# A change to a kernel

A Trainium2 kernel in Tile. Each change is traced through the code before it is run; then its result is given, and at the end why.

## The inputs

From the reference program:

~~~python
D_MODEL = 1024
BATCH = 1
SEQ = 512
DEPTH = 1
HEAD_DIM = 64
ROPE_THETA = 10000.0
RMS_EPS = 1e-6
NEG_INF = -1e30
Q_BLOCK = 64
A_HEADS = 8
IDX_HEADS = 8
IDX_DIM = 32
DSA_TOPK_MAX = 256
B_HEADS = 8
B_KV_HEADS = 2
B_GROUP = B_HEADS // B_KV_HEADS
CMP_LEN = 32
CMP_STRIDE = 16
CMP_HIDDEN = 128
SLC_LEN = 64
SLC_TOPN = 16
WINDOW = 512
N_GROUPS = 4
EXPERTS_PER_GROUP = 8
N_EXPERTS = N_GROUPS * EXPERTS_PER_GROUP
TOP_K_INNER = 2
D_EXPERT = 256
MOE_BLOCK = 256
IN_SPLITS = (A_HEADS * HEAD_DIM, HEAD_DIM, HEAD_DIM, IDX_HEADS * IDX_DIM, IDX_DIM, IDX_HEADS,
             B_HEADS * HEAD_DIM, 6 * B_KV_HEADS * HEAD_DIM, 3 * B_HEADS, D_MODEL, D_MODEL)
IN_WIDTH = sum(IN_SPLITS)
SPLIT_POINTS = tuple(int(v) for v in np.cumsum(IN_SPLITS)[:-1])
DEPTH_2 = 2
MIX_WIDTH = D_MODEL
ATT_WIDTH = MIX_WIDTH // 2
FOURIER_WIDTH = MIX_WIDTH - ATT_WIDTH
N_HEADS = 8
HEAD_DIM_2 = ATT_WIDTH // (2 * N_HEADS)
V_HEAD_DIM = 2 * HEAD_DIM_2
N_FGROUPS = 4
Q_BLOCK_2 = 128
def setup_inputs(seed=0):
    out = dict(first_inputs(seed))
    for name, value in second_inputs(seed + 1).items():
        if name != "x":
            out[name + "_2"] = value
    return out
def setup_inputs(seed=0):
    import zlib
    import numpy as np
    out = dict(_drawn_inputs(seed))
    spreads = {}
    factors = {'pe_k': 8.0,
     'b_group': 8.0,
     'b_expert': 8.0,
     'norm_final': 2.699,
     'ln_in_g_2': 5.126,
     'ln_in_b_2': 3.022,
     'subln_g_2': 38.45,
     'b_f_2': 34.529,
     'ln1_g_2': 3.953,
     'ln1_b_2': 3.587,
     'ln2_g_2': 3.871,
     'ln2_b_2': 10.131}
    for name, (base, spread) in spreads.items():
        noise = np.random.default_rng([zlib.crc32(name.encode()), seed]).standard_normal(out[name].shape)
        drawn = base * np.exp(spread * noise) if base else spread * noise
        out[name] = jnp.asarray(drawn.astype(out[name].dtype))
    for name, factor in factors.items():
        out[name] = (out[name] * factor).astype(out[name].dtype)
    return out
~~~

## The kernel

This version passes the check below. Parts that the changes do not touch are left out, as marked.

~~~python
import math
from contextlib import ExitStack
import numpy as np
import concourse.bass as bass
import concourse.tile as tile
from concourse import mybir
import concourse._compat as _compat
def _warn_once_fixed(msg, *args, **kwargs):
    kwargs.pop("level", None)
_compat.warn_once_per_call_stack = _warn_once_fixed
_compat.log.warn_once_per_call_stack = _warn_once_fixed
try:
# ... lines 13 to 25 left out
D = 1024
NT = 4
KT = 8
# ... lines 29 to 88 left out
class Kernel:
    def __init__(self, ctx, tc, I):
        self.ctx, self.tc, self.nc, self.I = ctx, tc, tc.nc, I
# ... lines 92 to 96 left out
        self.hd = self.dr.tile([T, D], F32, name="hd", bufs=1)
# ... lines 98 to 127 left out
    def weave(self, chain, fill, ratio):
        live, owed, held = True, 0.0, False
        def step():
            nonlocal live, owed, held
            try:
                rest = next(fill)
                held = rest == "hold"
                if rest and not held:
                    owed -= rest
# ... lines 137 to 169 left out
    def flush(self, tiles=NT):
# ... lines 171 to 201 left out
    def pool(self, name, bufs=1, side="right", gap=0):
# ... lines 203 to 210 left out
    def wtile(self, src, kn, cols):
        raw, hi, lo = (self.wbuf(n, [128, kn, cols]) for n in "rhl")
        self.nc.sync.dma_start(raw, src)
# ... lines 214 to 219 left out
        for i in range(0, kn, kn // n):
            a = slice(i, i + kn // n)
            self.split(hi[:, a], lo[:, a], raw[:, a], hi_eng=eng and (self.nc.vector, None)[TUNE["hv"]], lo_eng=eng)
# ... lines 223 to 279 left out
    def gemmM(self, w2d, xh, xl, korder, sink, head=None, late=8):
        kt = len(korder)
        for c in range(2):
# ... lines 283 to 301 left out
            rest = []
            while done < kt:
                n = min(2, kt - done)
                rest.append((unit(done, n), done))
                done += n
            for t in range(NT):
                for (u, ks), base in rest:
# ... lines 309 to 330 left out
    def to_T(self, x, hh, hl, t):
        nc = self.nc
        for f in range(0, KT, 4):
# ... lines 334 to 340 left out
    def first_norm(self, hT, b1, ix):
        nc, I = self.nc, self.I
        xs = [b1.tile([128, 2, D], F32, tag=n, name="x") for n in ("vraw", "vhi")]
        gj = ix.tile([128, 3, D], F32, tag="QI", name="gj")
        def load(t):
            nc.sync.dma_start(xs[t // 2][:, t % 2], I["x"][0, t * 128:(t + 1) * 128])
        def norm(t):
            x = xs[t // 2][:, t % 2]
            with self.tc.high_priority():
                ss = ix.tile([128, 1], F32, tag="rn_s", name="rn_s", bufs=2)
                nc.scalar.activation(gj[:, 1 + t % 2], x, AF.Square, accum_out=ss)
                rs = self.rstd(ix, ss, 1.0 / D, 1e-6, t == 1)
                nc.vector.scalar_tensor_tensor(x, x, rs, gj[:, 0], op0=OP.mult, op1=OP.mult)
            return lambda: self.to_T(x, hT[0], hT[1], t)
        def rest():
# ... lines 356 to 359 left out
        nc.sync.dma_start(gj[:, 0], I["norm_mix"].to_broadcast([128, D]))
# ... lines 361 to 363 left out
        return rest
    def rope_tables(self, rt):
        nc, I = self.nc, self.I
# ... lines 367 to 373 left out
        for n in range(2):
# ... lines 375 to 380 left out
            rest = 2.0 * math.pi
            for step in (1 / 32, 2.0 ** -21, 0):
                c1 = math.floor(rest / step) * step if step else rest
                rest -= c1
# ... lines 385 to 392 left out
    def mixer1(self, hT):
        nc, I = self.nc, self.I
# ... lines 395 to 402 left out
        rest = self.first_norm(hT, b1, ix)
# ... lines 404 to 462 left out
        def pair_tiles(c0, dim, key):
            got = []
            def load():
                hi = [self.wbuf("h", [128, KT, 128]) for _ in range(2)]
                lo = [self.wbuf("l", [128, KT, 128]) for _ in range(2)]
                for k in range(0, KT, 4):
                    raw = self.wbuf("r", [128, 4, 256])
                    nc.sync.dma_start(raw, w[k * 128:(k + 4) * 128, c0:c0 + 256].rearrange("(k p) n -> p k n", p=128))
                    for f in range(2):
                        r = raw.rearrange("p k (h f d) -> p k h f d", f=2, d=dim // 2)[:, :, :, f]
# ... lines 473 to 503 left out
        kraw = b1.tile([128, KT, 352], F32, tag="kraw", name="kraw")
        def k_tiles():
# ... lines 506 to 508 left out
            rest()
            out = []
            for f in range(2):
                hi, lo = (self.wbuf(n, [128, KT, 128]) for n in "hl")
# ... lines 513 to 515 left out
            hi, lo = (self.wbuf(n, [128, KT, 128]) for n in "hl")
# ... lines 517 to 540 left out
        def proj_tok():
            raw = b1.tile([128, KT, 352], F32, name="vraw")
            hi = b1.tile([128, KT, 352], F32R, name="vhi")
            lo = b1.tile([128, KT, 352], F32R, tag="kraw", name="vlo")
            wv = w.rearrange("(k p) n -> p k n", p=128)
            for c, n, m in ((0, "va", 64), (64, "v_slc", 128), (192, "v_win", 128), (320, "wi", 8), (328, "gb", 24)):
                a = slice(c, c + m)
                nc.sync.dma_start(raw[:, :, a], wv[:, :, W_IN[n]:W_IN[n] + m])
                self.split(hi[:, :, a], lo[:, :, a], raw[:, :, a])
            for t in range(NT):
                ps = self.bank()
                a = slice(t * 128, (t + 1) * 128)
                for k in range(KT):
                    self.mm3(ps[:, :352], hh[:, k, a], hl[:, k, a], hi[:, k], lo[:, k], k == 0, k == KT - 1)
# ... lines 555 to 570 left out
        def compress():
# ... lines 572 to 595 left out
            for which in "kv":
# ... lines 597 to 599 left out
                for c in range(0, 16, 8):
                    raw = self.wbuf("r", [128, 8, 128])
                    hl1 = cp.tile([128, 8, 2, 128], F32R, tag="w1", name="w1", bufs=2)
                    nc.sync.dma_start(raw, w1[:, c:c + 8])
                    self.split(hl1[:, :, 0], hl1[:, :, 1], raw)
# ... lines 605 to 713 left out
    def attend1(self, hT, DR, B, top_k, rt):
        nc, I = self.nc, self.I
# ... lines 716 to 718 left out
        tiles, rows, out, bias_of, bias = {}, {}, {}, {}, []
# ... lines 720 to 734 left out
        def sums(kind, i, nm, z):
# ... lines 736 to 741 left out
            if kind != "D":
# ... lines 743 to 747 left out
        def q_part(kind, i):
            n = {"D": "qa", "S": "qr", "W": "qr", "C": "qn"}[kind]
# ... lines 750 to 756 left out
            yield ({"D": "qa"}.get(kind, "qb")), 4.0
# ... lines 758 to 762 left out
            if kind == "C":
# ... lines 764 to 772 left out
                nc.vector.tensor_reduce(nm, s, axis=AX.X, op=OP.max, negate=True)
                nc.vector.tensor_add(s, s, nm[:, :, None].to_broadcast([128, 8, 32]))
                def tail():
                    nc.scalar.activation(s, s, AF.Exp)
                    nc.vector.tensor_reduce(z, s, axis=AX.X, op=OP.add)
                    self.after(TUNE["qt2"], lambda: sums(kind, i, nm, z))
                self.after(TUNE["qt1"], tail)
            else:
                if kind == "D" and i:
                    yield ("mask", i), 1.0
                for h in range(8):
                    v = {"D": 0, "S": 1 + h // 4, "W": 3 + h // 4}[kind]
# ... lines 785 to 787 left out
                    if kind == "D" and i:
# ... lines 789 to 791 left out
                    nc.vector.tensor_reduce(nm[:, h:h + 1], ps[:, :wd], axis=AX.X, op=OP.max, negate=True)
# ... lines 793 to 809 left out
        def k_part(kind, i):
# ... lines 811 to 813 left out
            for g in range(2):
# ... lines 815 to 817 left out
                v = {"D": 0, "S": 1 + g, "W": 3 + g, "C": g}[kind]
                nj = 1 if kind == "C" else i + 1
                def pv(j, ph, pl, po=out[g], g=g, v=v):
# ... lines 821 to 831 left out
                    d = DR["oa" if kind == "D" else "ob"]
                    nc.sync.dma_start(d[g * 256:(g + 1) * 256, i * 128:(i + 1) * 128].rearrange("(a p) t -> p a t", p=128), o)
                    made[kind == "D"] += 1
                for j in range(nj):
# ... lines 836 to 841 left out
                    else:
# ... lines 843 to 845 left out
                        if kind == "D" and i:
# ... lines 847 to 883 left out
        def units():
            us = [(k, i) for i in TUNE["o1"] for k in "SWC"] + [("D", i) for i in TUNE["o2"]]
            for n in range(len(us) + 2):
                if n < len(us):
                    if us[n][0] == "D" and us[n][1]:
# ... lines 889 to 905 left out
        def end():
# ... lines 907 to 910 left out
            self.acc = [None] * KT
            for q in range(0, KT, 2):
# ... lines 913 to 927 left out
    def merge(self, DR):
        nc, I, tc = self.nc, self.I, self.tc
# ... lines 930 to 936 left out
        mh, ml = (mp.tile([128, KT, T], F32R, name=n) for n in ("mh", "ml"))
# ... lines 938 to 942 left out
        for k in range(0, 4, 2):
            a = slice(k, k + 2)
            raw = self.wbuf("r", [128, 2, T])
            nc.sync.dma_start(raw, DR["oa"].rearrange("(k p) t -> p k t", p=128)[:, a])
            hi, lo = both[:, 0, a], both[:, 1, a]
            self.split(hi, lo, raw)
            oa += [(hi[:, i], lo[:, i]) for i in range(2)]
        m = [None] * KT
        for q in range(0, KT, 2):
# ... lines 952 to 957 left out
        r = xp.tile([128, NT, D], F32, name="r")
        for t in range(NT):
            nc.sync.dma_start(r[:, t], I["x"][0, t * 128:(t + 1) * 128])
        self.H2 = H2h, H2l = [self.h2.tile([128, NT, D], F32R, tag=n, name=n) for n in ("H2h", "H2l")]
# ... lines 962 to 974 left out
        def sink(t, c, ps):
            with tc.high_priority():
# ... lines 977 to 980 left out
                if c:
                    v = rp.tile([128, 1], F32, tag="rs_v", name="rs_v", bufs=2)
                    rs[t] = rp.tile([128, 1], F32, tag="rs_r", name="rs_r", bufs=NT)
                    nc.vector.tensor_scalar(v, ss[:, t, 0:1], ss[:, t, 1:2], D * 1e-6, op0=OP.add, op1=OP.add)
# ... lines 985 to 1000 left out
        self.gemmM(I["w_out"][0], lambda k, a: mh[:, k, a], lambda k, a: ml[:, k, a], list(range(KT)), sink, late=TUNE["lw"])
        self.drain()
        R.held = []
# ... lines 1004 to 1011 left out
        R.held, R.half = None, halves[NT - 1]
# ... lines 1013 to 1031 left out
        I = self.I
# ... lines 1033 to 1055 left out
    def router_weights(self):
        nc, I = self.nc, self.I
        self.tp, self.tclose = self.pool("rt", side="left")
        self.wr = raw = self.tp.tile([128, KT, 36], F32, name="wr")
        gw = self.tp.tile([128, KT], F32, name="gw")
        nc.gpsimd.dma_start(gw, I["norm_ffn"][0].rearrange("(k p) -> p k", p=128))
        self.rbias = self.tp.tile([128, 36], F32, name="bias")
        for src, b, a, n in (("w_group", "b_group", 0, 4), ("w_expert", "b_expert", 4, 32)):
            nc.gpsimd.dma_start(raw[:, :, a:a + n], I[src][0].rearrange("(k p) n -> p k n", p=128))
# ... lines 1065 to 1067 left out
        self.after(TUNE["rs"], lambda: nc.vector.scalar_tensor_tensor(
            raw, raw, 32.0, gw[:, :, None].to_broadcast([128, KT, 36]), op0=OP.mult, op1=OP.mult))
    def router(self):
        nc, I, mp, rp = self.nc, self.I, self.mp, self.tp
        names = (f"x{i}" for i in range(1000))
        tl = lambda *s: rp.tile([128, *s], F32, name=next(names))
        wr, bias, tri = self.wr, self.rbias, self.tri
# ... lines 1075 to 1086 left out
        before = rp.tile([128, NT + 1, 32], F32R, name="before")
# ... lines 1088 to 1117 left out
        def choose(t, ac, rs):
# ... lines 1119 to 1123 left out
            nc.vector.tensor_reduce(gm, lt, axis=AX.X, op=OP.max)
            nc.vector.scalar_tensor_tensor(eq, lt, gm, i4, op0=OP.is_equal, op1=OP.mult)
            nc.vector.tensor_reduce(at, eq, axis=AX.X, op=OP.min)
# ... lines 1127 to 1140 left out
        def places(t):
# ... lines 1142 to 1146 left out
            with self.tc.high_priority():
# ... lines 1148 to 1151 left out
                nc.vector.tensor_reduce(self.pos[:, :, t], prod, axis=AX.X, op=OP.add)
                self.first_rows(t)
            nc.scalar.activation(rows[:, t], p, AF.Copy)
        def rest():
# ... lines 1156 to 1160 left out
            with self.tc.issue_after(self.gate):
                z = tl(NT)
                nc.scalar.activation(ge, ge, AF.Exp)
                nc.vector.tensor_reduce(z, ge, axis=AX.X, op=OP.add)
# ... lines 1165 to 1173 left out
        def blocks():
# ... lines 1175 to 1178 left out
            nc.vector.tensor_reduce(nb, ex.rearrange("p k e -> p e k"), axis=AX.X, op=OP.add)
# ... lines 1180 to 1196 left out
            nc.vector.tensor_reduce(self.pos2, prod2, axis=AX.X, op=OP.add)
# ... lines 1198 to 1222 left out
        R.logits, R.rest, R.close = logits, rest, self.tclose
# ... lines 1224 to 1232 left out
    def experts(self, R):
        nc, I, tc = self.nc, self.I, self.tc
# ... lines 1235 to 1245 left out
        def scaled(X, ps, u, ns, both=False):
            for i in range(2):
                x, p, g = X[:, 2 * u + i], ps[:, i * ns:(i + 1) * ns], self.gx[:, u, i:i + 1]
# ... lines 1249 to 1252 left out
        def gather(S, ns, X):
            for kt in range(0, KT, 2):
# ... lines 1255 to 1260 left out
                scaled(X, ps, kt // 2, ns)
# ... lines 1262 to 1265 left out
                for t in range(NT):
                    self.mm(ps[:m, q * 6:q * 6 + 6], S[:, t, q * m:(q + 1) * m], V[:, t], t == 0, t == NT - 1)
            s = ms.tile([128, np_, 6], F32, tag="si", name="si")[:m]
            w = ms.tile([128, 6, np_], F32, tag="sw", name="sw", bufs=3)[:m]
            idx = ms.tile([128, np_], I32, tag="ix", name="ix", bufs=3)[:m]
            nc.vector.tensor_copy(s, ps[:m, :6 * np_].rearrange("p (q n) -> p q n", n=6))
            nc.vector.tensor_tensor(w[:, 1], s[:, :, 5], eh, op=OP.is_equal)
            nc.vector.tensor_scalar(w[:, 2], w[:, 1], -1.0, 1.0, op0=OP.mult, op1=OP.add)
            nc.vector.tensor_add(w[:, 3:5].rearrange("p a q -> p q a"), s[:, :, 1:5:2], s[:, :, 2:5:2])
            nc.vector.tensor_mul(w[:, 3:5], w[:, 1:3], w[:, 3:5])
            nc.vector.tensor_add(w[:, 0], w[:, 3], w[:, 4])
            nc.vector.tensor_scalar(w[:, 1], s[:, :, 0], 0.0, 4095.0, op0=OP.is_equal, op1=OP.mult)
            nc.vector.scalar_tensor_tensor(w[:, 1], s[:, :, 0], -1.0, w[:, 1], op0=OP.add, op1=OP.add)
            nc.vector.tensor_copy(idx, w[:, 1])
            return w[:, 0], idx
        def up(X, n, unit):
            ps = self.bank()
            for u in range(4):
                ws = [unit("u", u) for _ in range(n)]
                for i in range(2):
                    for e, (w, _) in enumerate(ws):
                        r = slice(e * 64, e * 64 + 64)
                        self.mm(ps[r], X[:, 2 * u + i, r], w[:, i * 512:(i + 1) * 512], u == 0 and i == 0,
                                u == 3 and i == 1)
                for _, free in ws:
                    free()
            return ps
        def mid(ps, w, m):
            s = wp.tile([128, 256], F32, tag="s", name="s")[:m]
            nc.scalar.activation(s, ps[:m, :256], AF.Silu)
            nc.vector.scalar_tensor_tensor(s, ps[:m, 256:], w, s, op0=OP.mult, op1=OP.mult)
            return s
        def turn(s, m):
            ps = self.bank()
            f = s.rearrange("s (q i) -> s i q", i=2)
            for i in range(2):
                nc.tensor.transpose(ps[:, i * m:(i + 1) * m], f[:, i], self.ident[:m, :m])
            A = wp.tile([128, 2, 128], F32, tag="A", name="A")[:, :, :m]
            nc.scalar.activation(A, ps[:, :2 * m].rearrange("p (i s) -> p i s", i=2), AF.Copy)
            return A
        def down(A, n, unit, out):
            ps = [self.bank() for _ in range(2)]
            for i in range(2):
                ws = [unit("d", i) for _ in range(n)]
                for c in range(2):
                    for e, (w, _) in enumerate(ws):
                        r = slice(e * 64, e * 64 + 64)
                        self.mm(ps[c][r], A[:, i, r], w[:, c * 512:(c + 1) * 512], i == 0, i == 1)
                for _, free in ws:
                    free()
            for c in range(2):
                out(c, ps[c])
        def to_rows(Y, m):
            def out(c, ps):
                y = Y[:m, c * 512:(c + 1) * 512]
                if c:
                    nc.vector.tensor_copy(y, ps[:m])
                else:
                    nc.scalar.activation(y, ps[:m], AF.Copy)
            return out
        def scatter(Y, idx, m):
            self.last = nc.gpsimd.indirect_dma_start(out=self.hd, out_offset=bass.IndirectOffsetOnAxis(ap=idx, axis=0),
                                         in_=Y[:m], in_offset=None, bounds_check=T - 1, oob_is_err=False,
                                         compute_op=OP.add)
        def chunk(c):
            S = self.S
            if c:
                pos = ms.tile([128, 2, NT], F32, tag="pc", name="pc")
                nc.vector.tensor_scalar(pos, self.pos, -256.0 * c, None, op0=OP.add)
                S = choose(pos, 256)
            yield
            X = wp.tile([128, KT, 256], F32, tag="X", name="X")
            if c:
                yield from gather(S, 256, X)
            else:
                for u in range(4):
                    scaled(X, R.banks[u], u, 256, True)
            got[c] = X, S
            if c:
                info(c)
# ... lines 1346 to 1352 stand in the diff
            n = nc.values_load(self.nblk[0:1, 0:1], min_val=0, max_val=16)
            with tc.For_i(0, n, 1):
                le = wp.tile([128, 32], F32, tag="le", name="le")
                eb = wp.tile([128, 1], F32, tag="eb", name="eb")
                nc.vector.tensor_scalar(le, self.cum, blk, None, op0=OP.is_le)
                nc.vector.tensor_reduce(eb, le, axis=AX.X, op=OP.add)
                nc.vector.tensor_copy(eid, eb[0:1])
                e = nc.values_load(eid[0:1, 0:1], engines=[mybir.EngineType.SP], min_val=0, max_val=31)
                off = wp.tile([128, 1], F32, tag="off", name="off")
                nc.vector.tensor_scalar(off, blk, 64.0, None, op0=OP.mult)
                pos = ms.tile([128, 2, NT], F32, tag="pc", name="pc")
                nc.vector.tensor_scalar(pos, self.pos2, off, None, op0=OP.subtract)
                S = choose(pos, 64)
                w, idx = slot_info(S, eb[:64], 1, 64)
# ... lines 1367 to 1373 stand in the diff
                down(A, 1, unit, to_rows(Y, 64))
                scatter(Y, idx, 64)
                nc.vector.tensor_scalar(blk, blk, 1.0, None, op0=OP.add)
        unit = lambda kind, k: self.next_unit()
        got = {}
        first = chunk(0)
        next(first)
        wp, wclose = self.pool("mw", 2, gap=72)
        self.run(first)
        R.rest()
        R.close()
        def xr(all=0):
            x = self.wx.tile([128, 2, 512], F32R, tag="xr", name="Yr", bufs=self.MB[0])
            return x if all else x[:, 0]
        def halves(out):
            def f(c, ps):
                out.append((xr(), xr()))
                self.split(*out[c], ps)
            return f
        prev = None
        Y14, Y15 = [], []
        for p in range(17):
            c = p // 2
            if p % 2 == 0:
                nxt = chunk(c + 1) if c + 1 < 8 else iter(())
            if p < 16:
                X = got[c][0][:, :, p % 2 * 128:p % 2 * 128 + 128]
                if p % 2 == 0:
                    next(nxt, None)
                ps = up(X, 2, unit)
                if not p:
# ... lines 1405 to 1411 stand in the diff
            if p == 16:
                break
            next(nxt, None)
            next(nxt, None)
            if prev:
                if p < 15:
                    Y = wp.tile([128, D], F32, tag="Y", name="Y", bufs=1)
                    down(A, 2, unit, to_rows(Y, 128))
                    scatter(Y, prev[1], 128)
                else:
                    back = self.to_tokens(got[7][1], xr(1).rearrange("p k n -> p (k n)"))
                    down(A, 2, unit, halves(Y14))
            if p % 2:
                self.run(nxt)
            prev = s, idx[:, p % 2:p % 2 + 1]
        hd = self.hd.rearrange("(t p) d -> p t d", p=128)
        x1 = self.h2.tile([128, NT, D], F32, tag="H2h", name="x1")
        for t in range(NT):
            nc.sync.dma_start(x1[:, t], hd[:, t])
        rows = []
        for n, src in (("h", "norm_final"), ("l", "ln_in_g_2"), ("h", "ln_in_b_2")):
            row = self.w.tile([128, D], F32, tag="w" + n, name="row", bufs=self.WB[n])
            nc.sync.dma_start(row, I[src].rearrange("(o n) -> o n", o=1).to_broadcast([128, D]))
            rows.append(row)
        down(A, 2, unit, halves(Y15))
        wclose()
        wyclose()
        msclose()
        nh = self.new_hT()
        p, close = self.pool("fo", 2, side="left")
        sums = [[self.bank() for _ in range(2)] for _ in range(NT)]
        for t in range(NT):
            for ps, ya, yb in zip(sums[t], Y14, Y15):
                for i, y in enumerate((*ya, *yb)):
                    self.mm(ps, back[:, t, i // 2], y, i == 0, False)
            for c, ps in enumerate(sums[t]):
                self.mm(ps, self.ident, x1[:, t, c * 512:(c + 1) * 512], False, True)
        self.wxclose()
        self.mclose()
        self.h2close()
        return self.first_out(nh, sums, rows, p, close)
    def to_tokens(self, S, back):
        nc = self.nc
        back = back.rearrange("p (t a n) -> p t a n", t=NT, a=2)
        for a in range(2):
            ps = self.bank()
            for t in range(NT):
                nc.tensor.transpose(ps[:, t * 128:(t + 1) * 128], S.bitcast(F32)[:, t, a * 128:(a + 1) * 128],
                                    self.ident)
            nc.scalar.activation(back[:, :, a], ps.rearrange("p (t n) -> p t n", t=NT), AF.Copy)
        return back
    def first_out(self, nh, xs, rows, p, close):
        nc = self.nc
        gf, g, b = rows
        nc.vector.tensor_scalar(g, g, 32.0, None, op0=OP.mult)
        for t, ps in enumerate(xs):
            a = slice(t * 128, (t + 1) * 128)
            x = p.tile([128, D], F32, name="x", bufs=NT)
            u = p.tile([128, D], F32, name="u", bufs=2)
            j = p.tile([128, D], F32, name="j", bufs=1)
            ss, mm = (p.tile([128, 2], F32, tag=n, name=n) for n in ("ss", "mm"))
            q, m, vs = (p.tile([128, 1], F32, tag=n, name=n) for n in ("q", "m", "vs"))
            for c in range(2):
                cs = slice(c * 512, (c + 1) * 512)
                nc.vector.scalar_tensor_tensor(u[:, cs], ps[c], 1.0, gf[:, cs], op0=OP.mult, op1=OP.mult,
                                               accum_out=mm[:, c:c + 1])
                nc.scalar.activation(j[:, cs], ps[c], AF.Square, accum_out=ss[:, c:c + 1])
            nc.vector.tensor_scalar(m, mm[:, 0:1], mm[:, 1:2], -1.0 / D, op0=OP.add, op1=OP.mult)
            nc.scalar.activation(j, u, AF.Square, bias=m, accum_out=vs)
            nc.vector.tensor_scalar(q, ss[:, 0:1], ss[:, 1:2], 1e-5, op0=OP.add, op1=OP.mult)
            nc.vector.tensor_scalar(q, q, vs, 1e-11 * D, op0=OP.add, op1=OP.add)
            nc.gpsimd.tensor_tensor(q, q, self.mhalf, op=OP.pow)
            nc.vector.scalar_tensor_tensor(u, u, m, g, op0=OP.add, op1=OP.mult)
            for c in range(2):
                cs = slice(c * 512, (c + 1) * 512)
                if c < TUNE["fx"][t]:
                    nc.scalar.activation(x[:, cs], u[:, cs], AF.Copy, scale=q)
                    nc.gpsimd.tensor_add(x[:, cs], x[:, cs], b[:, cs])
                else:
                    nc.vector.scalar_tensor_tensor(x[:, cs], u[:, cs], q, b[:, cs], op0=OP.mult, op1=OP.add)
            nc.gpsimd.dma_start(self.hd[a], x)
            if t < 2:
                self.to_T(x, nh[0], nh[1], t)
# ... lines 1495 to 1498 left out
    def new_hT(self):
        p, close = self.pool("hT", side="left")
        hh = p.tile([128, KT, T], F32R, name="hTh")
        hl = p.tile([128, KT, T], F32R, name="hTl")
        return hh, hl, close
    def ffn(self, l, hT, last=None):
        nc, I = self.nc, self.I
# ... lines 1506 to 1533 left out
    def rows(self):
        p, close = self.pool("r", side="left")
        r = p.tile([128, NT, D], F32, name="r")
# ... lines 1537 to 1542 left out
    def norm_gemm(self, w, xh, xl, korder, g, b, last=None, head=None, rows=None):
# ... lines 1544 to 1554 left out
        g = self.row_bcast(sp, g, D, "lng")
        b = self.row_bcast(sp, b, D, "lnb")
# ... lines 1557 to 1579 left out
    def mixer2(self, l, hT):
        nc, I = self.nc, self.I
# ... lines 1582 to 1596 left out
        nc.vector.tensor_reduce(ls, lj, axis=AX.X, op=OP.add)
# ... lines 1598 to 1652 left out
        def q_phase(j):
# ... lines 1654 to 1657 left out
            for i in range(NT):
                for r in range(4):
# ... lines 1660 to 1663 left out
                    nc.vector.tensor_reduce(nm[:, i, r:r + 1], ps, axis=AX.X, op=OP.max, negate=True)
# ... lines 1665 to 1732 left out
        def norm(j, op, sq):
# ... lines 1734 to 1742 left out
            def rest():
# ... lines 1744 to 1747 left out
            tails.append(self.after(TUNE["sq2"] if j < 3 else 0.0, rest))
# ... lines 1749 to 1832 left out
    def fourier_weights(self, l, ap):
        nc, I = self.nc, self.I
        mh, ml = (ap.tile([128, 4, 2, 128], F32R, name=n, bufs=1) for n in ("mh", "ml"))
        raw = self.wbuf("r", [128, 6, 128])
        cc, wf = raw[:, :2], raw[:, 2:]
# ... lines 1838 to 1847 left out
        nc, I = self.nc, self.I
# ... lines 1849 to 1913 left out
def kernel(**inputs):
# ... lines 1915 to 1918 left out
    arrays, I = {}, {}
# ... lines 1920 to 1922 left out
        I[name] = nc.dram_tensor(f"in_{name}_dram", a.shape, mybir.dt.from_np(a.dtype), kind="ExternalInput").ap()
    out = nc.dram_tensor("out_0_dram", (T, D), F32, kind="ExternalOutput").ap()
# ... lines 1925 to 1927 left out
    return r.results[0]["out_0_dram"].reshape(1, T, D)
~~~

## The check

Each version is built for the chip and then run in the instruction-level simulator with its race detector on. The run must end, and the outputs must be finite and agree with the reference within bounds. A version can fail by a data race, a semaphore race, a deadlock, NaN or inf, wrong values, a read of memory that it has not written, or a refusal by the build. The simulator fills memory that was never written with NaN and refuses most reads of bytes that still belong to an earlier tile. Tile gives a tile its slot at its first write; tiles of one tag take their slots in the order in which the code first writes them, while other ready work may be reordered; a deadlock over slots is found when the kernel is built.

## Change 1, to the kernel above

~~~diff
--- before.py
+++ after.py
@@ -1346,7 +1346,8 @@
         def info(c):
             got[c] += slot_info(got[c][1], self.ehalf[:, 2 * c:2 * c + 2], 2, 128)
         def rest_of_rows():
-            Xs, Y = (wp.tile([128, n], F32, name="rest", tag=f"rest{n}", bufs=1) for n in (KT * 64, D))
+            flat = wp.tile([128, 2560], F32, tag="X", name="flat")
+            Xs, Y = flat[:, :512], flat[:, 1536:]
             blk = mp.tile([128, 1], F32, name="blk")
             nc.vector.memset(blk, 0.0)
             eid = mp.tile([1, 1], I32, name="eid")
@@ -1367,7 +1368,7 @@
                 X = Xs.rearrange("p (k s) -> p k s", k=KT)
                 self.run(gather(S, 64, X))
                 def unit(kind, k):
-                    raw = wp.tile([128, D], F32, tag="Y", name="Y", bufs=1)
+                    raw = flat[:, 512:1536]
                     nc.sync.dma_start(raw, self.unit_src(kind, e, k))
                     return raw, lambda: None
                 A = turn(mid(up(X, 1, unit), w, 64), 64)
@@ -1405,7 +1406,7 @@
                     info(0)
                 w, idx = got[c][2:]
                 s = mid(ps, w[:, p % 2:p % 2 + 1], 128)
-            if not p:
+            if p == 15:
                 rest_of_rows()
             if prev:
                 A = turn(prev[0], 128)
~~~

### Trace

1. The diff, hunk by hunk.
- Hunk 1: tags `rest512` and `rest1024` (bufs=1) go. One tile `flat` [128, 2560] F32 under tag `X` of `wp` replaces them, with `Xs` = columns 0:512 and `Y` = columns 1536:2560.
- Hunk 2: the loop's weight buffer `raw` becomes `flat[:, 512:1536]` instead of a tile of tag `Y`.
- Hunk 3: `rest_of_rows()` is called at p == 15 instead of p == 0. This moves its tiles (`X`, `s`, `A`, `le`, `eb`, `off`, `pc`, `si`, `sw`, `ix` among them) and banks to a later place in each tag's order.

2. Extents of `flat`. `Xs` is 512 = KT * 64 columns, which fits `rearrange("p (k s) -> p k s", k=KT)`. `raw` is 1024 columns, and `up` reads `w[:, 0:512]` and `w[:, 512:1024]`, as does `down`. `Y` is 1024 columns. The three ranges 0:512, 512:1536 and 1536:2560 are disjoint. Each is written before it is read: `gather` fills X, the DMA fills raw, and `to_rows` fills Y before `scatter`. The reuse of `raw` over 4 + 2 units is an overlap within one tile, which Tile orders.

3. Space. The `X` slots grow from 8 * 256 * 4 = 8192 to 10240 bytes. With `self.pool("mw", 2, gap=72)` that is two slots, +4096. Removed are 2048 + 4096 = 6144. The pool shrinks by 2048 bytes, so space is no worry.

4. Does `flat` get an `X` slot at p = 15? The order of tag `X` is chunks 0..7, then `flat`. Chunk 7 is made while p = 12 and 13 and read by `up` at p = 14 and 15. Chunk 6 was last read by `up` at p = 13. `flat` is first written after the p = 15 `up` has been traced, so chunk 6's slot is free. Nothing writes a tenth `X`. Closed.

5. Does S of chunk 7 survive `S = choose(pos, 64)`? It is read afterwards by `self.to_tokens(got[7][1], ...)`. The body of `choose` is left out. In the old place chunk 1's S was likewise live over the loop: `next(nxt, None)` had run its `choose`, and its `gather` came after. The liveness is of the same size, but the slots themselves cannot be read here, so nothing is rested on it.

6. `sw` and `ix` have bufs=3. At p = 15 chunk 7's `w` has been read by both `mid` calls, and chunk 6's `idx` was last read by the scatter at p = 14. One loop tile more fits.

7. Tag `s`: `wp.tile([128, 256], F32, tag="s", name="s")` has no bufs of its own, so it has the pool's 2. Trips by hand, old place:
- p = 0: `mid` writes s0; `prev` is None. The loop's `mid` writes a second `s`, and its `turn` reads it inside the loop. Two slots suffice.
- p = 1: s1 takes the loop's slot, then `turn(prev[0])` reads s0.
- p = 7: s6 is `prev[0]`, s7 is new, and `turn` frees s6 later in that trip.

8. The new place, p = 15. `prev[0]` is s14, set by `prev = s, idx[...]` at the end of p = 14. `s = mid(ps, w[:, p % 2:p % 2 + 1], 128)` writes s15 before the call. Are both still needed? s14 is read by `A = turn(prev[0], 128)`, which stands after `rest_of_rows()`. s15 is read by the `turn` of p = 16. So both slots are occupied when the loop's `mid(up(X, 1, unit), w, 64)` makes its first write, `nc.scalar.activation(s, ...)`, to a third `s`.

9. Could anything free a slot before it? s14 is freed only by the two `nc.tensor.transpose` instructions of `turn`, traced after the `For_i`. The loop is control flow with a full barrier at its back edge by default, so work traced behind it does not belong before its body. That `turn` is also followed by `A` of s14, which comes after the loop's `A` in tag order, and the loop's `A` depends on the loop's own `s`. s15 is released still later. The loop's `s` waits for s14's release, s14's release waits for code behind the loop, and the loop waits for its `s`. Whether `n` is 0 at run time is irrelevant, since slots are given when the kernel is built.

10. Remaining places. Tag `A`: A13 was used up by `down` at p = 14, so the loop's `A` has a slot. `Y` now has one user fewer. The scatter into `self.hd` is still traced before the `x1` loads, so those reads are ordered behind it. Banks: p = 15's `ps` is read by `mid` before the call and can be released.

11. Weighing. The packing in `flat` holds. The moved call puts a third live tile in the two-slot tag `s`: s14, s15 and the loop's own. That cycle is independent of data and schedule and is met at the build, ahead of any value check. The forecast is a deadlock over slots.

Verdict before the run: it deadlocks (chance of passing: 4 in 100).

### Result

The version deadlocked.

~~~text
DeadlockException: Deadlock detected!
Tile s_7284 (needed by I-7138, BassTileLoopBlock from kernel.py::1355) is waiting for a slot of tag 's' (without tag= or offset=, a tile's tag is its name) of pool 'mw' (bufs=2); all of that tag's slots are held by s_7076, s_7117.
Tile wr_7813 (needed by I-7816, InstDMACopy from kernel.py::213) is waiting for a slot of tag 'wr' (without tag= or offset=, a tile's tag is its name) of pool 'w' (bufs=2); all of that tag's slots are held by wr_7754, wr_7769.
Tile wh_7770 (needed by I-7773, InstActivation from kernel.py::198) is waiting for a slot of tag 'wh' (without tag= or offset=, a tile's tag is its name) of pool 'w' (bufs=4); all of that tag's slots are held by row_7352, row_7356, wh_7592, wh_7598.
If the tiles on a line above must be live at the same time, raise bufs= for their tag or give some of them another tag.
  line 1926, in kernel: with _tile.TileContext(nc) as tc:
~~~

## Trying a fix

Steps 8 and 9 found it: `s_7076` and `s_7117` are s14 and s15, filling tag `s` (bufs=2), and `s_7284` is the tile the loop needs. The `wr` and `wh` waits are likely downstream. The loop must follow s14's `turn`.

~~~diff
--- before.py
+++ after.py
@@ -1407,8 +1407,8 @@
                 w, idx = got[c][2:]
                 s = mid(ps, w[:, p % 2:p % 2 + 1], 128)
+            if prev:
+                A = turn(prev[0], 128)
             if p == 15:
                 rest_of_rows()
-            if prev:
-                A = turn(prev[0], 128)
             if p == 16:
                 break
~~~

After `turn(prev[0], 128)`, s14 can be released, leaving s15 and the loop's `s` in two slots. The new risk is tag `A`: A14 now lives across the loop, but A13 was read by `down` at p = 14, so the loop's `A` fits. No bytes are added. The scatter still precedes the `x1` loads. The left-out slots of `choose`, and the `wr` and `wh` waits if not downstream, remain the main doubt. Chance of passing: 85 in 100.

The patched version passed the check.

The pass confirms that reading s14 ahead of the loop breaks the cycle and that `A` and the left-out slots of `choose` suffice; it was not run on a chip. With the `wr` and `wh` waits gone as well, their reading as downstream is supported. The patch cures the fault and keeps `flat` and the p = 15 call. It gives up only the place of s14's `turn` behind the loop.

## Why change 1 failed

The rule is Tile's: a tag has `bufs` slots, and a slot returns only after its tile's last access. The loop block waited here for the release of s14, whose `turn` is traced behind the loop and was not ordered before it. Before the change the call stood under `if not p:`, where `prev` was None, so only one `s` was live when the loop asked for its own.

On a chip. The build stops while the instructions are being ordered, so no program exists and nothing reaches a chip.

The trace in hindsight. The forecast was right. Step 8 and the cycle at the end of step 9 decided it: two live `s` tiles, the loop's third, and the releasing `turn` traced behind the loop.

Step 5 noted that the body of `choose` is left out and rested nothing on it. Step 10's remark on banks leans on the left-out `bank`. Step 9's claim that work traced behind the loop does not belong before its body is false as a rule: the message lists `row_7352` and `row_7356`, which fit the two `row` tiles of tag `wh` loaded behind the loop, as holding slots while the loop block still waits. The order of tag `A` does not keep s14 from its release either, since `A` is written after the transposes have read s14. The likely reason that the transposes did not move ahead is that their `self.bank()` tile comes behind the loop's banks in tag order; `bank` is left out, so this is inferred. The `wr` and `wh` waits were not foreseen.

The patched version keeps `flat` and the p = 15 call, so its pass settles the doubts of steps 2 to 6 and 10 for that ordering in the simulator.

To carry over. When a call that contains a `For_i` is moved, count for each tag the tiles that are still to be read after the call plus at least the most that are live at once inside it. Where the sum exceeds `bufs`, put enough last reads before the call, raise `bufs`, or give some of the tiles another tag.
